# A change to a kernel

A Trainium2 kernel in Tile. Each change is traced through the code before it is run; then its result is given, and at the end why.

## The inputs

From the reference program:

~~~python
D_MODEL = 1024
BATCH = 1
SEQ = 1024
DEPTH = 1
DEC_BATCH = 8
DEC_SEQ = 4
PAST_LEN = 8192
PAGE_SIZE = 128
D_MIX = D_MODEL
D_SSD = D_MIX // 2
SSD_HEAD_DIM = 64
SSD_HEADS = D_SSD // SSD_HEAD_DIM
SSD_GROUPS = 2
SSD_STATE = 128
SSD_CONV_W = 4
SSD_CHUNK = 128
SSD_CONV_DIM = D_SSD + 2 * SSD_GROUPS * SSD_STATE
D_S5 = D_MIX - D_SSD
S5_CH = 16
S5_GROUPS = D_S5 // S5_CH
S5_STATE = 64
S5_DT_MIN = 0.001
S5_DT_MAX = 0.1
SSD_DT_MIN = 0.001
SSD_DT_MAX = 0.1
D_FF = -(-8 * D_MODEL // (3 * 256)) * 256
IN_PROJ = D_SSD + SSD_CONV_DIM + SSD_HEADS + D_S5
N_ADA = 6
EPS = 1e-6
kernel_name = "hymba_ssd_s5_adaln_decode_step"
~~~

The reference program's inputs, by name, type and shape:

~~~text
x_prompt: float32 [1, 1024, 1024]
x_sample: float32 [8, 4, 1024]
c_prompt: float32 [1, 1024]
c_sample: float32 [8, 1024]
state_ssd: float32 [1, 8, 8, 64, 128]
state_conv: float32 [1, 8, 3, 1024]
state_s5_re: float32 [1, 8, 32, 64]
state_s5_im: float32 [1, 8, 32, 64]
w_ada: float32 [1, 1024, 6144]
b_ada: float32 [1, 6144]
norm1_g: float32 [1, 1024]
w_in: float32 [1, 1024, 2056]
conv_w: float32 [1, 4, 1024]
conv_b: float32 [1, 1024]
ssd_dt_bias: float32 [1, 8]
ssd_A_log: float32 [1, 8]
ssd_D: float32 [1, 8]
ssd_norm_g: float32 [1, 512]
s5_A_re: float32 [1, 32, 64]
s5_A_im: float32 [1, 32, 64]
s5_log_step: float32 [1, 32]
s5_B_re: float32 [1, 32, 64, 16]
s5_B_im: float32 [1, 32, 64, 16]
s5_C_re: float32 [1, 32, 16, 64]
s5_C_im: float32 [1, 32, 16, 64]
s5_D: float32 [1, 512]
w_glu: float32 [1, 512, 512]
b_glu: float32 [1, 512]
w_out: float32 [1, 1024, 1024]
norm2_g: float32 [1, 1024]
w_ffn_gate: float32 [1, 1024, 2816]
w_ffn_up: float32 [1, 1024, 2816]
w_ffn_down: float32 [1, 2816, 1024]
w_ada_f: float32 [1024, 2048]
b_ada_f: float32 [2048]
normf_g: float32 [1024]
~~~

## The kernel

This version passes the check below. Parts that the changes do not touch are left out, as marked.

~~~python
import numpy as np
import concourse.bass as bass
from concourse import mybir
F32 = mybir.dt.float32
F32R = mybir.dt.float32r
I32 = mybir.dt.int32
AF = mybir.ActivationFunctionType
ALU = mybir.AluOpType
# ... lines 9 to 16 stand in the diff
               ("mgt", 128), ("dmask", 16), ("same", 8), ("scmask", 64)):
    CST[_n] = (_o, _w)
    _o += _w
    if _n == "msgt":
        CST1 = _o
# ... lines 22 to 34 left out
MAN = {mybir.EngineType.PE}
MAN0 = {mybir.EngineType.PE, mybir.EngineType.DVE, mybir.EngineType.Activation, mybir.EngineType.Pool}
def build(tc, nc, A, O):
    V, S, G, T, SY = nc.vector, nc.scalar, nc.gpsimd, nc.tensor, nc.sync
    mult, add, sub = ALU.mult, ALU.add, ALU.subtract
    uid = [0]
    def nm(p):
        uid[0] += 1
        return f"{p}_{uid[0]}"
    stack = []
    def pool(name, side="left", **k):
        p = tc.tile_pool(name=name, bufs=k.pop("bufs", 1), side=side, **k)
        h = p.__enter__()
        stack.append((name, p))
        return h
    def close(name):
        for i in range(len(stack) - 1, -1, -1):
            if stack[i][0] == name:
                stack.pop(i)[1].__exit__(None, None, None)
                return
    cp = pool("const")
    st = pool("stream")
    ub = pool("ub")
# ... lines 58 to 65 left out
    drp = pool("dram", space=DRAM)
# ... lines 67 to 69 left out
    def dma(o, i):
        if anchor[0] is None:
            return SY.dma_start(o, i)
        with tc.issue_after(anchor[0].ins):
            return SY.dma_start(o, i)
    def tl(p, shape, tag, dt=F32, bufs=1):
        return p.tile(shape, dt, tag=tag, name=nm(tag), bufs=bufs)
    def ps(shape=(128, 512)):
        return phase["pool"].tile(list(shape), F32, tag="ps", name=nm("ps"), bufs=phase["ps"])
    def psm():
        return phase["pool"].tile([128, 512], F32, tag="mm", name=nm("mm"), bufs=phase["mm"])
    def tt(e, o, a, b, op):
        e.tensor_tensor(o, a, b, op)
    def ts(o, a, s1, s2=None, o0=mult, o1=add, e=None):
        if s2 is None:
            (e or V).tensor_scalar(o, a, s1, None, o0)
        else:
            (e or V).tensor_scalar(o, a, s1, s2, o0, o1)
    def stt(o, a, s, b, o0, o1):
        V.scalar_tensor_tensor(o, a, s, b, o0, o1)
    def act(o, a, f, bias=0.0, scale=1.0):
        S.activation(o, a, f, bias=bias, scale=scale)
    def mm(o, l, r, start=True, stop=True):
        T.matmul(o, l, r, start=start, stop=stop)
# ... lines 94 to 97 left out
    C = {n: cst[:, o:o + w] if o < CST1 else cst2[:, o - CST1:o - CST1 + w] for n, (o, w) in CST.items()}
    P = {n: par[:, o:o + w] if o < PAR1 else par2[:, o - PAR1:o - PAR1 + w] for n, (o, w) in PAR.items()}
    ones = tl(cp, [128, 128], "ones")
    V.memset(ones, 1.0)
    ident = C["ident"]
    c1 = tl(cp, [128, 64], "c1")
    cs = tl(cp, [128, 8, 32], "cs")
    mod = tl(cp, [128, 64, 9], "mod")
    def raw_tile():
        return tl(st, [128, 2048], "raw", bufs=2)
    def split_h(raw, h, e, to=None):
        hi, lo = to or [tl(st, [128, 1024], t, F32R, bufs=2) for t in ("wh", "wl")]
        r = raw[:, 1024 * h:1024 * h + 1024]
        act(hi, r, AF.Copy)
        tt(e, lo, r, hi.bitcast(F32), sub)
        return hi, lo
    def split_w(raw, lo_eng):
        return [split_h(raw, h, lo_eng[h] if type(lo_eng) is tuple else lo_eng) for h in range(2)]
    def pair(src, lo_eng=G):
        raw = raw_tile()
        dma(raw, src)
        return split_w(raw, lo_eng)
    def group(o, wk, rk, mid=None):
        n = len(wk)
        for s in range(3):
            for k in range(n):
                if mid and n * s + k in mid:
                    mid[n * s + k]()
                w = wk[k][1 if s == 2 else 0]
                r = rk[k][1 if s == 1 else 0]
                mm(o, w, r, start=(s == 0 and k == 0), stop=(s == 2 and k == n - 1))
    def ada_load(m0, n, p, tag, bufs):
        raw = tl(p, [128, 1024 * n], tag, bufs=bufs).rearrange("p (k c) -> p k c", k=8)
        ld = dma(raw, A["w_ada"][m0 // 2].rearrange("p (k c) -> p k c", c=256)[:, :, 128 * (m0 % 2):128 * (m0 % 2 + n)])
        return raw, ld
    def ada_mm(raw, n, pt="pa"):
        pa = pap.tile([128, 512], F32, tag=pt, name=nm("pa"), bufs=1)
# ... lines 135 to 152 left out
    def ada(m0, n, p, tag, bufs, pt="pa"):
        raw, ld = ada_load(m0, n, p, tag, bufs)
        ada_fin(m0, n, *ada_mm(raw, n, pt))
        return ld
    ada_next = [16]
    def ada_more(n):
        for _ in range(n):
            if ada_next[0] < 64:
                ada(ada_next[0], 1, st, "arw", 1)
                ada_next[0] += 1
    ada_raw = [None]
    ada_open = [None]
    def ada_a():
        m = ada_next[0]
        if ada_raw[0] is not None:
            ada_open[0] = (m, 1) + ada_mm(ada_raw[0], 1)
            m = ada_next[0] = m + 1
        ada_raw[0] = ada_load(m, 1, st, "arw", 1)[0] if m < 64 else None
    def ada_b():
        ada_fin(*ada_open[0])
# ... lines 173 to 182 stand in the diff
        if table:
            act(t, ms, AF.Sqrt)
            V.reciprocal(y, t)
        else:
            V.tensor_scalar(it, ms.bitcast(I32), 1, None, ALU.logical_shift_right)
            yield
            V.tensor_scalar(it, it, -1, 0x5F3759DF, mult, add)
            yield
        for r in (2,) if table else range(3):
# ... lines 192 to 197 left out
    def root_table(src):
        dm = tl(cp, [128, 1], "dm")
        act(dm, src, AF.Square)
        act(dm, dm, AF.Sqrt)
    def nbt(pt="nb"):
        return pap.tile([128, 512], F32, tag=pt, name=nm("nb"), bufs=1)
    def rstd(accs, w, pt, table=False):
        p1, rs, n, steps = rstd_steps(accs, w, pt, table)
        for _ in steps:
            pass
        return p1, rs, n
    def rstd_steps(accs, w, pt, table=False):
        p1 = nbt(pt)
# ... lines 211 to 215 left out
        rs = tl(cp, [128, 4], "rs", bufs=2)[:, 0:n]
        return p1, rs, n, rsqrt_steps(rs, p1[:, 384:384 + 2 * n].rearrange("p (c z) -> p c z", z=2)[:, :, 0], n,
                                      1.0 / 1024, table)
    def spread(p1, rs, n):
        for c in range(n):
            mm(p1[:, 128 * c:128 * c + 128], rs[:, c:c + 1].to_broadcast([128, 128]), ident)
        return p1
    def norm_mod(b, k, d, x, rstd, ia, ib, w):
        wp = w if b < 2 else 256
        stt(d[:, 0:wp], x[:, 0:wp], mod[:, ia + k, 0:1], rstd[:, 0:wp], mult, mult)
        if b == 2:
            a = mod[:, ia + k, 1:9].unsqueeze(2).to_broadcast([128, 8, 4])
            bb = mod[:, ib + k, 1:9].unsqueeze(2).to_broadcast([128, 8, 4])
            dv = d[:, 256:288].rearrange("p (b l) -> p b l", l=4)
# ... lines 230 to 232 left out
    def bias_hl(b, k, d, ib, hi, lo, w, full, e):
        wp = w if b < 2 else 256
# ... lines 235 to 242 left out
    def sq_acc(acc, src, w, first, e, p=None, bufs=2):
# ... lines 244 to 251 left out
    def ub_tiles(b):
        w = BL[b][1]
        return (tl(ub, [128, 8, w], f"uh{b}", F32R), tl(ub, [128, 8, w], f"ul{b}", F32R))
# ... lines 255 to 260 left out
        raw = tl(xp, [128, 2048], "araw", bufs=3).rearrange("p (k c) -> p k c", k=8)
# ... lines 262 to 268 left out
        c0, w = BL[b]
# ... lines 270 to 303 left out
        c0, w = BL[b]
# ... lines 305 to 308 left out
        wp = BL[b][1] if b < 2 else 256
# ... lines 310 to 322 left out
    og = {}
    def u_mm(b, k):
        w = BL[b][1]
        for hh, p in ((0, 0), (0, 2), (1, 0), (1, 2), (0, 1), (1, 1)):
# ... lines 327 to 335 left out
        c0, w = BL[b]
# ... lines 337 to 347 left out
        rs = tl(cp, [128, 9], "rs", bufs=2)[:, 0:3 * n]
# ... lines 349 to 356 left out
        rb = tl(xp, [128, w], f"rb{b}")
        act(rb, PQ[b][:, 0:w], AF.Copy)
        RB.append(rb)
        og[1, b] = ps()
    def warm(n):
        for _ in range(n):
            mm(og[0, 2][:, 0:128], ones, ones)
    def wk8(w):
        return [(w[0][:, 128 * k:128 * k + 128], w[1][:, 128 * k:128 * k + 128]) for k in range(8)]
# ... lines 366 to 371 left out
    U = [ub_tiles(b) for b in range(3)]
    dtraw = tl(cp, [128, 9, 8], "dtraw")
    with tc.manual_schedule(engines=MAN0):
# ... lines 375 to 387 left out
        rs = stat_r(0, 2)
# ... lines 389 to 422 left out
        rs = stat_r(2, 1)
# ... lines 424 to 463 left out
    og = [og[hh, b] for hh in range(2) for b in range(3)]
    ws = pair(A["w_in"][1], V)
# ... lines 466 to 485 left out
    tmp = tl(st, [128, 1024], "arw")
# ... lines 487 to 514 left out
    p1 = nbt("pa")
# ... lines 516 to 529 left out
    ta, tb, tn = s16("ta"), s16("tb"), s16("tn")
# ... lines 531 to 547 left out
    step, mag, th = s16("step"), s16("mag"), s16("th")
# ... lines 549 to 585 left out
    def cmul(e, ore, oim, ar, ai, br, bi, t1, t2, conj=False):
# ... lines 587 to 655 left out
        t0 = 4 * q
# ... lines 657 to 689 left out
        for g2 in range(2):
# ... lines 691 to 696 left out
        ks = tl(s5, [128, 240], "ks")
# ... lines 698 to 719 left out
        t0 = 4 * q
# ... lines 721 to 735 left out
        t1, t2 = tl(s5, sq3, "tp1"), tl(s5, sq3, "tp2")
        g2 = tl(s5, [128, 2, 4, 128], "g2", bufs=2)
# ... lines 738 to 815 left out
        for b, (c0, wd) in enumerate(BL):
# ... lines 817 to 831 left out
    ws = pair(A["w_in"][2], G)
# ... lines 833 to 842 left out
    for i in range(4):
        ws = pair(A["w_in"][4 + i], G)
        for h in range(2):
            xst = conv_tile((4, 5, 6, 7, 0, 1, 2, 3)[2 * i + h], ws[h])
            ada_more(2)
    dma(O["convp"], convp)
    dma(O["convs"], convs)
    close("s5")
# ... lines 851 to 859 stand in the diff
    def z_unit(h, b):
        c0, wd = BL[b]
        o = in_group(ws[h], b)
        act(yT[:, 2 + h, c0:c0 + wd], o[:, 0:wd], AF.Copy)
    ST = {}
    def ct(c, shape, tag, bufs):
        if c == 8:
            return tl(sd, shape, tag + "8")
        return tl(sd, shape, tag, bufs=bufs)
# ... lines 869 to 888 left out
    def ssd_a(c):
# ... lines 890 to 911 left out
        rows = [slice(0, n)] if c < 8 else [slice(32 * j, 32 * j + 32) for j in range(4)]
# ... lines 913 to 1014 left out
    def smp_state(q, js):
# ... lines 1016 to 1018 left out
        for g in range(2):
            for j in js:
                r = slice(32 * j, 32 * j + 32)
                mm(pst[j][:, 256 * g:256 * g + 256], Bm[r, g],
                   s["Xd"][r, 4 * g:4 * g + 4].rearrange("p h q -> p (h q)"))
        for j in js:
# ... lines 1025 to 1051 stand in the diff
    ts(bg2, P["b_glu"], 0.5)
# ... lines 1053 to 1073 stand in the diff
            for i in range(2):
                sq_acc(acc, yT[:, 2 * g + i, c0:c0 + w], w, i == 0, V)
            GN[b].append(acc)
    def gn_stat(b):
        p1 = nbt()
        for g in range(2):
            for c in range(3):
                i = 6 * g + 2 * c
                mm(p1[:, 384 + i:385 + i], GN[b][g][:, 128 * c:128 * c + 128], ones[:, 0:1])
        rs = tl(gl, [128, 6], "grs", bufs=2)
# ... lines 1084 to 1102 stand in the diff
    PG, PV = [G] * 4, [G, V, G, V]
    with tc.manual_schedule(engines=MAN):
        ada_a()
        glu_load(0)
        z_unit(0, 0)
# ... lines 1108 to 1114 left out
        dma(yT[:, 0:2, :], zd.rearrange("m p t -> p m t"))
        smp_load(0)
        ssd_a(1)
        h = ssd_b(0, None)
        ssd_a(8)
        smp_out(0)
# ... lines 1121 to 1126 stand in the diff
        glu_in(0)
        ssd_yd(8)
        h = ssd_b(1, h)
        ssd_a(2)
        ssd_r(3, PV)
        glu_in(1)
        ada_a()
        ada_b()
# ... lines 1135 to 1168 left out
        gn_out(0, 0)
        h = ssd_b(5, h)
        gn_sq(1)
        glus(wg, 2)
        gn_out(0, 1)
        glus(wg, 2)
        ada_a()
        ssd_a(7)
# ... lines 1177 to 1192 stand in the diff
    ada_more(40 - ada_next[0])
    close("sd")
# ... lines 1195 to 1494 stand in the diff
            s5p=(128, 2, 16), s5s=(128, 2, 16, 8))
def pack(I):
    f = np.float32
    I = {k: np.asarray(v) for k, v in I.items()}
    A = {}
    x = np.concatenate([I["x_prompt"][0], I["x_sample"].reshape(32, 1024)], 0)
    A["xT"] = x.T.reshape(8, 128, 1056)
    wa = np.concatenate([I["w_ada"][0], I["w_ada_f"]], 1)
    A["w_ada"] = wa.reshape(8, 128, 32, 256).transpose(2, 1, 0, 3).reshape(32, 128, 2048)
    def tiles(w, kt):
        n = w.shape[1] // 128
        t = w.reshape(kt, 128, n, 128).transpose(2, 1, 0, 3).reshape(n, 128, kt * 128)
        return t
    def pairs(t):
        n = t.shape[0] // 2
        return t.reshape(n, 2, 128, t.shape[2]).transpose(0, 2, 1, 3).reshape(n, 128, -1)
    wi = I["w_in"][0]
    wt = np.concatenate([wi[:, 1544:2056], wi[:, 0:512], wi[:, 1024:1536], wi[:, 512:1024]], 1)
    A["w_in"] = pairs(tiles(wt, 8))
    wd = np.zeros((1024, 32), f)
# ... lines 1515 to 1529 stand in the diff
        a = a.reshape(16, 2, 64, *r)
        return np.moveaxis(a, 0, 2).reshape(128, 16, *r)
    A["s5bc"] = np.stack([gp(I["s5_B_re"][0]), gp(I["s5_B_im"][0]),
                          gp(I["s5_C_re"][0].transpose(0, 2, 1)), gp(I["s5_C_im"][0].transpose(0, 2, 1))], 1)
    A["s5v"] = np.concatenate([gp(I["s5_A_re"][0]), gp(I["s5_A_im"][0]),
                               gp(np.broadcast_to(I["s5_log_step"][0][:, None], (32, 64)))], 1)
    def col(v):
        return v.reshape(-1, 128).T
# ... lines 1538 to 1577 left out
def unpack(R):
    y = R["yT"].reshape(1024, 1056).T
    yp = np.ascontiguousarray(y[:1024]).reshape(1, 1024, 1024)
# ... lines 1581 to 1592 left out
    return tuple(np.ascontiguousarray(a) for a in o)
def kernel(**inputs):
# ... lines 1595 to 1599 left out
    A = {n: nc.dram_tensor(n, a.shape, F32, kind="ExternalInput").ap() for n, a in arrays.items()}
    O = {n: nc.dram_tensor(n, s, F32, kind="ExternalOutput").ap() for n, s in OUTS.items()}
# ... lines 1602 to 1605 left out
~~~

## The check

Each version is built for the chip and then run in the instruction-level simulator with its race detector on. The run must end, and the outputs must be finite and agree with the reference within bounds. A version can fail by a data race, a semaphore race, a deadlock, NaN or inf, wrong values, a read of memory that it has not written, or a refusal by the build. The simulator fills memory that was never written with NaN and refuses most reads of bytes that still belong to an earlier tile. Tile gives a tile its slot at its first write; tiles of one tag take their slots in the order in which the code first writes them, while other ready work may be reordered; a deadlock over slots is found when the kernel is built. The race detector takes semaphore waits and drains, with what follows from them, as order. Queue order serves between TensorE's matmuls and transposes, except in the row-tile case below; on another engine it does not order a compute instruction's write after an earlier compute instruction's read, whatever the distance. It also counts as data races, when nothing orders them, two engines on one PSUM bank and 32-partition quadrant, reads included; two matmuls from different row tiles of one tiling mode into one bank and quadrant; and two Pool instructions in which different Q7 cores both read or both write the same 16 partitions, the cores being counted from each operand's start partition. A wait on an engine's compute instruction covers its earlier compute instructions. Most reads of SBUF or PSUM bytes last written under another tensor's name are refused, padding included.

## Change 1, to the kernel above

~~~diff
--- before.py
+++ after.py
@@ -9,8 +9,8 @@
 PSUM = bass.MemoryType.PSUM
 DRAM = bass.MemoryType.DRAM
 BL = ((0, 384), (384, 384), (768, 288))
-NF = 22
-GROUPS = (4, 4, 4, 3, 3, 4)
+NB = 264
+NP = 11
 CST = {}
 _o = 0
 for _n, _w in (("ident", 128), ("mle", 128), ("sel", 9), ("smq", 2), ("msle", 32), ("msgt", 32),
@@ -173,10 +173,10 @@
     def rsqrt(o, ssq, n, scale, table=False):
         for _ in rsqrt_steps(o, ssq, n, scale, table):
             pass
-    def rsqrt_steps(o, ssq, n, scale, table=False):
-        ms = tl(cp, [128, 9], "rq_m", bufs=2)[:, 0:n]
-        t = tl(cp, [128, 9], "rq_t", bufs=2)[:, 0:n]
-        it = tl(cp, [128, 9], "rq_i", I32, bufs=2)[:, 0:n]
+    def rsqrt_steps(o, ssq, n, scale, table=False, rows=128):
+        ms = tl(cp, [128, 9], "rq_m", bufs=2)[0:rows, 0:n]
+        t = tl(cp, [128, 9], "rq_t", bufs=2)[0:rows, 0:n]
+        it = tl(cp, [128, 9], "rq_i", I32, bufs=2)[0:rows, 0:n]
         ts(ms, ssq, scale, 1e-6, mult, add)
         yield
         y = it.bitcast(F32)
@@ -851,9 +851,9 @@
     close("s5c")
     close("cv")
     psum_phase("2", 2, 4)
-    yp = pool("yp")
+    yp = pool("yp", side="right")
     yT = tl(yp, [128, 4, 1056], "yT")
-    gl = pool("gl")
+    gl = pool("gl", side="right")
     sd = pool("sd", side="right")
     xadv = xad.rearrange("m p t -> p m t")
     ws = pair(A["w_in"][3], G)
@@ -1025,27 +1025,29 @@
             hb = HS.pop(4 * q + j)
             tt(V, hb, hb, pst[j], add)
             dma(O["ssds"][4 * q + j], hb)
-    MX = [ub_tiles(b) for b in range(3)]
-    def natural(gq, b):
-        n = 48 if b < 2 else 32
-        return gq[:, :, 8 + 48 * b:8 + 48 * b + n].rearrange("p i n -> p n i")
+    MXT = {}
+    def mix_tiles():
+        close("ub")
+        mxp = pool("mx")
+        for h in range(2):
+            for k in range(8):
+                for n in range(2):
+                    MXT[h, k, n] = tl(mxp, [128, 528], f"m{h}{k}{n}", F32R)
+        return mxp
+    def mx(h, k, b):
+        return MXT[h, k, b // 2][:, NB * (b % 2):NB * (b % 2) + NB]
     def glu_load(q):
         GQ[q] = tl(gl, [128, 8, 136], "gq")
         dma(GQ[q], ygd[128 * q:128 * q + 128])
     GQ = {}
     def glu_in(q):
         gq = GQ.pop(q)
-        for b in range(3):
-            wp = 384 if b < 2 else 256
-            mh, ml_ = MX[b]
-            parts = [(natural(gq, b), slice(0, wp), 8)]
-            if b == 2:
-                parts.append((gq[:, 0:4, 0:8].rearrange("p l n -> p n l"), slice(256, 288), 4))
-            for src, sl, r in parts:
-                hi = mh[:, q, sl].rearrange("p (n r) -> p n r", r=r)
-                lo = ml_[:, q, sl].rearrange("p (n r) -> p n r", r=r)
-                act(hi, src, AF.Copy)
-                tt(G, lo, src, hi.bitcast(F32), sub)
+        for n, c0, c1, part in ((0, 0, 528, gq[:, :, 8:74]), (1, 0, 496, gq[:, :, 74:136]),
+                                (1, 496, 528, gq[:, 0:4, 0:8])):
+            src = part.rearrange("p i n -> p n i")
+            hi, lo = (MXT[h, q, n][:, c0:c1].rearrange("p (n r) -> p n r", r=src.shape[2]) for h in range(2))
+            act(hi, src, AF.Copy)
+            tt(G, lo, src, hi.bitcast(F32), sub)
         if q < 3:
             glu_load(q + 1)
     bg2 = tl(cp, [128, 4], "bg2")
@@ -1053,21 +1055,20 @@
     def glu_unit(wg, m, b):
         wv = [(wg[m // 2][0][:, 512 * (m % 2) + 128 * k:512 * (m % 2) + 128 * k + 128],
                wg[m // 2][1][:, 512 * (m % 2) + 128 * k:512 * (m % 2) + 128 * k + 128]) for k in range(4)]
-        c0, w = BL[b]
-        mh, ml_ = MX[b]
+        w = NB
         o = psm()
-        group(o[:, 0:w], wv, [(mh[:, k, :], ml_[:, k, :]) for k in range(4)])
+        group(o[:, 0:w], wv, [(mx(0, k, b), mx(1, k, b)) for k in range(4)])
         sg = tl(gl, [128, 384], "sg", bufs=2)[:, 0:w]
         act(sg, o[:, 0:w], AF.Tanh, bias=bg2[:, m:m + 1], scale=0.5)
         act(sg, sg, AF.Copy, 0.5, 0.5)
         gf = tl(gl, [128, 384], "gf", bufs=2)[:, 0:w]
-        tt(V, gf, mh[:, m, :].bitcast(F32), ml_[:, m, :].bitcast(F32), add)
+        tt(V, gf, mx(0, m, b).bitcast(F32), mx(1, m, b).bitcast(F32), add)
         tt(V, gf, gf, sg, mult)
-        act(mh[:, 4 + m, :], gf, AF.Copy)
-        tt(G, ml_[:, 4 + m, :], gf, mh[:, 4 + m, :].bitcast(F32), sub)
+        act(mx(0, 4 + m, b), gf, AF.Copy)
+        tt(G, mx(1, 4 + m, b), gf, mx(0, 4 + m, b).bitcast(F32), sub)
     GN = {}
     def gn_sq(b):
-        c0, w = BL[b]
+        c0, w = NB * b, NB
         GN[b] = []
         for g in range(2):
             acc = tl(gl, [128, 384], "gac", bufs=2)
@@ -1084,19 +1085,19 @@
         rsqrt(rs, p1[:, 384:396].rearrange("p (c z) -> p c z", z=2)[:, :, 0], 6, 1.0 / 256)
         GN[b] = rs
     def gn_out(b, g):
-        c0, w = BL[b]
-        mh, ml_ = MX[b]
+        c0, w = NB * b, NB
         rs = GN[b]
         pb = nbt()
         for c in range(3):
-            mm(pb[:, 128 * c:128 * c + 128], rs[:, 3 * g + c:3 * g + c + 1].to_broadcast([128, 128]), ident)
+            n = min(128, w - 128 * c)
+            mm(pb[:, 128 * c:128 * c + n], rs[:, 3 * g + c:3 * g + c + 1].to_broadcast([128, 128]), ident[:, 0:n])
         for i in range(2):
             m = 2 * g + i
             gf = tl(gl, [128, 384], "gf", bufs=2)[:, 0:w]
             stt(gf, yT[:, m, c0:c0 + w], P["norm_g"][:, m:m + 1], pb[:, 0:w], mult, mult)
-            act(mh[:, m, :], gf, AF.Copy)
-            tt(G, ml_[:, m, :], gf, mh[:, m, :].bitcast(F32), sub)
-    GU = [(m, b) for b in range(3) for m in range(4)]
+            act(mx(0, m, b), gf, AF.Copy)
+            tt(G, mx(1, m, b), gf, mx(0, m, b).bitcast(F32), sub)
+    GU = [(m, b) for b in range(4) for m in range(4)]
     def glus(wg, n):
         for _ in range(n):
             glu_unit(wg, *GU.pop(0))
@@ -1121,6 +1122,7 @@
         z_unit(1, 1)
         ssd_r(2, PV)
         z_unit(1, 2)
+        mxp = mix_tiles()
         wg = pair(A["w_glu"])
         act(yT[:, 2:4, :], yT[:, 2:4, :], AF.Silu)
         y_gate(0, HS.pop("Ec"))
@@ -1177,16 +1179,22 @@
         gn_stat(1)
         ada_b()
         h = ssd_b(6, h)
+        gn_sq(2)
         ada_a()
         glus(wg, 4)
         ada_b()
         h = ssd_b(7, h)
+        gn_sq(3)
+        gn_stat(2)
         gn_out(1, 1)
         gn_out(1, 0)
-    gn_sq(2)
-    gn_stat(2)
-    gn_out(2, 0)
-    gn_out(2, 1)
+        glus(wg, 2)
+        gn_stat(3)
+        gn_out(2, 0)
+        gn_out(2, 1)
+        glus(wg, 2)
+        gn_out(3, 0)
+        gn_out(3, 1)
     dma(O["ssdp"], h)
     ada_next[0] += 1
     ada_fin(ada_next[0] - 1, 1, *ada_mm(ada_raw[0], 1))
@@ -1195,300 +1203,393 @@
     close("gl")
     close("yp")
     psum_phase("3", 6, 0)
-    x2p = pool("x2", side="right")
-    x2 = tl(x2p, [128, 8, 1056], "x2")
-    acc2 = [tl(x2p, [128, 384], "acc2", bufs=4) for b in range(3)]
-    def residual(o, m, b, ig, c0=None, w=None):
-        if c0 is None:
-            c0, w = BL[b]
-        wp = w if b < 2 else 256
-        d = x2[:, m, c0:c0 + wp]
-        stt(d, o[:, 0:wp], mod[:, ig + m, 0:1], d, mult, add)
-        if b == 2:
-            tmp = tl(x2p, [128, 8, 4], "rtmp", bufs=2)
-            tt(V, tmp, o[:, 256:288].rearrange("p (b l) -> p b l", l=4),
-               mod[:, ig + m, 1:9].unsqueeze(2).to_broadcast([128, 8, 4]), mult)
-            ds_ = x2[:, m, 1024:1056].rearrange("p (b l) -> p b l", l=4)
+    vb0 = pool("vb0")
+    x2p1 = pool("x2p1")
+    x2p0 = pool("x2p0")
+    hpA = pool("hpA", side="right")
+    x2 = [tl(p, [128, 8, 528], "x2") for p in (x2p0, x2p1)]
+    acc2 = [tl(x2p1, [128, NB], f"acc{b}") for b in range(4)]
+    x2d = drp.tile([128, 8, 1056], F32, tag="x2d", name="x2d")
+    hd = {(p, n): drp.tile([128, NB * NP], F32, tag=f"hd{p}{n}", name=f"hd{p}{n}") for p in range(1, 8) for n in range(2)}
+    wd = [drp.tile([4, 128, 128 * NP], F32, tag=f"wd{q}", name=f"wd{q}") for q in range(4)]
+    def residual(o, m, b):
+        n, c0 = b // 2, NB * (b % 2)
+        wp = NB if b < 3 else 232
+        d = x2[n][:, m, c0:c0 + wp]
+        stt(d, o[:, 0:wp], mod[:, 16 + m, 0:1], d, mult, add)
+        if b == 3:
+            tmp = tl(x2p1, [128, 8, 4], "rtmp", bufs=2)
+            tt(V, tmp, o[:, 232:264].rearrange("p (b l) -> p b l", l=4),
+               mod[:, 16 + m, 1:9].unsqueeze(2).to_broadcast([128, 8, 4]), mult)
+            ds_ = x2[1][:, m, 496:528].rearrange("p (b l) -> p b l", l=4)
             tt(V, ds_, ds_, tmp, add)
-    def out_group(w, m, b):
-        c0, wd = BL[b]
+    def square(acc, src, first):
+        if first:
+            act(acc, src, AF.Square)
+        else:
+            sq = tl(cp, [128, 384], "sq", bufs=2)[:, 0:NB]
+            act(sq, src, AF.Square)
+            tt(V, acc, acc, sq, add)
+    def out_group(w, m, b, mid=None):
         o = psm()
-        group(o[:, 0:wd], wk8(w), [(MX[b][0][:, k, :], MX[b][1][:, k, :]) for k in range(8)])
-        residual(o, m, b, 16)
-        sq_acc(acc2[b], x2[:, m, c0:c0 + wd], wd, m == 0, V)
-    hp = pool("hp")
-    VV = []
-    def norm2_a(b, k):
-        c0, w = BL[b]
-        if k % 2 == 0:
-            N2[b, k // 2] = tl(hp, [128, 1056], ("hh", "hl")[k // 2 % 2], F32, bufs=5)
-        t = N2[b, k // 2][:, 384 * (k % 2):384 * (k % 2) + w]
-        norm_mod(b, k, t, x2[:, k, c0:c0 + w], Q[b], 32, 24, w)
-    def norm2(b, k):
-        c0, w = BL[b]
-        if k == 0:
-            VV.append(ub_tiles(b))
-        for j in range(k + 2 if k else 0, min(k + 2, 7) + 1):
-            norm2_a(b, j)
-        t = N2[b, k // 2][:, 384 * (k % 2):384 * (k % 2) + w]
-        bias_hl(b, k, t, 24, VV[b][0][:, k, :], VV[b][1][:, k, :], w, b == 2 or k % 4 != 3, G)
-    def gate_mm(w, b, mid=None):
-        o = psm()
-        group(o[:, 0:BL[b][1]], wk8(w), [(VV[b][0][:, k, :], VV[b][1][:, k, :]) for k in range(8)], mid)
-        return o
-    def gated(og, ou, hh_, hl_, b):
-        c0, w = BL[b]
-        sg = tl(hp, [128, 384], "sgt", bufs=2)[:, 0:w]
-        act(sg, og[:, 0:w], AF.Silu)
-        tt(V, sg, sg, ou[:, 0:w], mult)
-        act(hh_[:, c0:c0 + w], sg, AF.Copy)
-        tt(V, hl_[:, c0:c0 + w], sg, hh_[:, c0:c0 + w].bitcast(F32), sub)
-    N2 = {}
-    Q = [None] * 3
+        group(o[:, 0:NB], wk8(w), [(mx(0, k, b), mx(1, k, b)) for k in range(8)], mid)
+        residual(o, m, b)
+        n = b // 2
+        square(acc2[b], x2[n][:, m, NB * (b % 2):NB * (b % 2) + NB], m == 0)
+        if b % 2:
+            dma(x2d[:, m, 528 * n:528 * n + 528], x2[n][:, m, :])
+    def stat(accs, p1, i, table):
+        for e, acc in enumerate(accs):
+            for c in range(3):
+                q = i + 6 * e + 2 * c
+                mm(p1[0:88, q:q + 1], acc[:, 88 * c:88 * c + 88], ones[:, 0:1])
+        n = 3 * len(accs)
+        rs = tl(cp, [128, 9], "rs", bufs=2)[0:88, 0:n]
+        return rs, rsqrt_steps(rs, p1[0:88, i:i + 2 * n].rearrange("p (c z) -> p c z", z=2)[:, :, 0], n, 1.0 / 1024, table, 88)
+    def flat(rs, e, pb):
+        for c in range(3):
+            mm(pb[:, 88 * c:88 * c + 88], rs[:, 3 * e + c:3 * e + c + 1].to_broadcast([88, 128]), ident[0:88, 0:88])
+    PL = [[(mxp, f"m{h}{k}{n}") for k in range(8) for h in range(2)] for n in range(2)]
+    PL[0] = [(vb0, f"v{i}") for i in range(12)] + PL[0]
+    PLACE = {}
+    VF = [{}, {}]
+    def place(at, dt=F32R):
+        return at[0].tile([128, 2, NB], dt, tag=at[1], name=nm(at[1]), bufs=1)
+    def norm2(n, rb):
+        x = x2[n]
+        wp = 528 if n == 0 else 496
+        for kh in range(2):
+            for e in range(2):
+                d = x[:, 4 * kh:4 * kh + 4, NB * e:NB * e + NB]
+                tt(V, d, d, rb[e][:, 0:NB].unsqueeze(1).to_broadcast([128, 4, NB]), mult)
+            for k in range(4 * kh, 4 * kh + 4):
+                d = x[:, k, 0:wp]
+                if k % 2:
+                    act(d, d, AF.Identity, bias=mod[:, 24 + k, 0:1], scale=mod[:, 32 + k, 0:1])
+                else:
+                    ts(d, d, mod[:, 32 + k, 0:1], mod[:, 24 + k, 0:1])
+            if n:
+                dv = x[:, 4 * kh:4 * kh + 4, 496:528].rearrange("p k (b l) -> p k b l", l=4)
+                for q, op in ((32, mult), (24, add)):
+                    tt(V, dv, dv, mod[:, q + 4 * kh:q + 4 * kh + 4, 1:9].unsqueeze(3).to_broadcast([128, 4, 8, 4]), op)
+        b11, b12, b21, b22 = (x[:, 4 * kh:4 * kh + 4, NB * e:NB * e + NB] for kh in range(2) for e in range(2))
+        def form(p, src, e):
+            PLACE[n, p] = PL[n][0:4]
+            del PL[n][0:4]
+            VF[n][p] = []
+            for h in range(2):
+                s = src[:, 2 * h:2 * h + 2]
+                hi, lo = (place(PLACE[n, p][2 * h + i]) for i in range(2))
+                act(hi, s, AF.Copy)
+                tt(e, lo, s, hi.bitcast(F32), sub)
+                VF[n][p] += [(hi[:, i], lo[:, i]) for i in range(2)]
+        form(1, b11, V)
+        tt(V, b11, b12, b11, sub)
+        tt(V, b12, b22, b12, sub)
+        form(3, b22, G)
+        tt(V, b22, b22, b11, sub)
+        form(6, b22, V)
+        form(5, b11, G)
+        form(2, b21, V)
+        form(7, b12, G)
+        tt(V, b21, b21, b22, sub)
+        form(4, b21, V)
+    ORD = (1, 6, 5, 2, 7, 4, 3)
+    OPEN = (1, 6, 5, 4)
+    BANK = {1: 1, 2: 1, 6: 6, 7: 6, 5: 5, 3: 5, 4: 4}
+    WS = [(st, "wh", 2), (st, "wl", 2), (st, "wh", 2), (st, "wl", 2), (hpA, "wf", 1)]
+    wsi = [0]
+    def wslot():
+        p, t, n = WS[wsi[0] % len(WS)]
+        wsi[0] += 1
+        return tl(p, [128, 1024], t, F32R, bufs=n)
+    def product(o, wv, xv, first, mid=None):
+        n = len(wv)
+        for s in range(3):
+            for k in range(n):
+                if mid and n * s + k in mid:
+                    mid[n * s + k]()
+                T.matmul(o, wv[k][1 if s == 2 else 0], xv[k][1 if s == 1 else 0], start=first and s == 0 and k == 0,
+                         stop=(s == 2 and k == n - 1), skip_group_check=True)
+    def gu_forms(j, mat):
+        raw = raw_tile()
+        dma(raw, A["w_gu"][j, mat])
+        a11, a12, a21, a22 = (raw[:, 512 * q:512 * q + 512] for q in range(4))
+        sm = tl(st, [128, 1024], "arw")
+        a, c = sm[:, 0:512], sm[:, 512:1024]
+        F = {}
+        def form(p, src):
+            t = wslot()
+            hi, lo = t[:, 0:512], t[:, 512:1024]
+            act(hi, src, AF.Copy)
+            tt(G, lo, src, hi.bitcast(F32), sub)
+            F[p] = [(hi[:, 128 * k:128 * k + 128], lo[:, 128 * k:128 * k + 128]) for k in range(4)]
+        form(1, a11)
+        tt(V, a, a21, a22, add)
+        tt(V, c, a, a11, sub)
+        form(6, c)
+        form(5, a)
+        form(2, a12)
+        tt(V, a, a11, a21, sub)
+        form(7, a)
+        form(4, a22)
+        tt(V, c, a12, c, sub)
+        form(3, c)
+        return F
+    HB = [{}, {}]
+    def gt(p, t, n):
+        return tl(p, [128, NB], f"{t}{n}")
+    def hid(j, p, n, t):
+        dma(hd[p, n][:, NB * j:NB * j + NB], t)
+    def post(j, mat, p, n):
+        s = HB[n]
+        o = s[BANK[p]][:, 0:NB]
+        q = "gu"[mat]
+        if p == 1:
+            s["X"] = gt(hpA, q + "x", n)
+            act(s["X"], o, AF.Copy)
+        elif p == 6:
+            s["U"] = gt(hpA, q + "u", n)
+            tt(V, s["U"], s["X"], o, add)
+        elif p == 2:
+            if mat == 0:
+                s["h11"] = gt(hpA, "g1", n)
+                act(s["h11"], o, AF.Silu)
+            else:
+                tt(V, s["h11"], s["h11"], o, mult)
+                hid(j, 1, n, s["h11"])
+        elif p == 7:
+            tt(V, s["X"], s["X"], o, add)
+            e = gt(hpA, "g2" if mat == 0 else "ue", n)
+            tt(V, e, s["X"], s[5][:, 0:NB], add)
+            if mat == 0:
+                s["h22"] = e
+                act(e, e, AF.Silu)
+            else:
+                tt(V, s["h22"], s["h22"], e, mult)
+                hid(j, 3, n, s["h22"])
+        elif p == 4:
+            x = s["X"]
+            tt(V, x, x, o, add)
+            if mat == 0:
+                s["h21"] = x
+                act(x, x, AF.Silu)
+            else:
+                tt(V, s["h21"], s["h21"], x, mult)
+                hid(j, 2, n, s["h21"])
+        elif p == 3:
+            u = s["U"]
+            tt(V, u, u, o, add)
+            if mat == 0:
+                s["h12"] = u
+                act(u, u, AF.Silu)
+                return
+            h11, h12, h21, h22 = (s[t] for t in ("h11", "h12", "h21", "h22"))
+            tt(V, h12, h12, u, mult)
+            t1, t2, t4 = (gt(hpB, t, n) for t in ("ta", "tb", "tc"))
+            tt(G, t1, h12, h11, sub)
+            hid(j, 5, n, t1)
+            tt(G, h12, h22, h12, sub)
+            hid(j, 7, n, h12)
+            tt(G, t2, h22, t1, sub)
+            hid(j, 6, n, t2)
+            tt(G, t4, h21, t2, sub)
+            hid(j, 4, n, t4)
+    def gu(j, mat, ns, F, mids={}):
+        for p in ORD:
+            for n in ns:
+                if p in OPEN:
+                    HB[n][p] = psm()
+                product(HB[n][BANK[p]][:, 0:NB], F[p], VF[n][p], p in OPEN, mids.get((p, n)))
+                post(j, mat, p, n)
+    def dn_sums(j):
+        raw = raw_tile()
+        dma(raw.rearrange("p (q c) -> p q c", q=16), A["w_dn"].rearrange("q p c -> p q c")[:, :, 128 * j:128 * j + 128])
+        a11, a12, a21, a22 = (raw[:, 512 * q:512 * q + 512] for q in range(4))
+        sm = tl(st, [128, 1024], "arw")
+        a, c = sm[:, 0:512], sm[:, 512:1024]
+        tt(V, a, a21, a22, add)
+        tt(V, c, a, a11, sub)
+        tt(V, a21, a11, a21, sub)
+        tt(V, a12, a12, c, sub)
+        for q, t in enumerate((a, c, a21, a12)):
+            dma(wd[q].rearrange("m p c -> p m c")[:, :, 128 * j:128 * j + 128], t.rearrange("p (m c) -> p m c", m=4))
     anchor[0] = xst
-    for i in range(4):
-        ws = pair(A["w_out"][i])
-        for hh in range(2):
-            dma(x2[:, 2 * i + hh, :], A["xT"][2 * i + hh])
-        if i < 3:
-            for b in range(3):
-                for hh in range(2):
-                    out_group(ws[hh], 2 * i + hh, b)
-    raw = raw_tile()
-    dma(raw, A["w_gu"][0])
-    with tc.manual_schedule(engines=MAN0):
-        hh_ = tl(hp, [128, 1056], "hh", F32R, bufs=5)
-        hl_ = tl(hp, [128, 1056], "hl", F32R, bufs=5)
-        def stat(b):
-            Q[b] = rstd_steps([acc2[b]], BL[b][1], ("nb", "pa")[b % 2], True)
-        def step(b, n):
-            for _ in range(n):
-                next(Q[b][3], None) if type(Q[b]) is tuple else 0
-        def flat(b):
-            Q[b] = spread(*Q[b][:3])
-        def last(hh, b, mid=None):
-            o = psm()
-            group(o[:, 0:BL[b][1]], wk8(ws[hh]), [(MX[b][0][:, k, :], MX[b][1][:, k, :]) for k in range(8)], mid)
-            return o
-        def sqr(hh, b):
-            c0, wd = BL[b]
-            SQ[b] = tl(cp, [128, 384], "sq", bufs=2)
-            act(SQ[b][:, 0:wd], x2[:, 6 + hh, c0:c0 + wd], AF.Square)
-        def addsq(b):
-            wd = BL[b][1]
-            tt(V, acc2[b][:, 0:wd], acc2[b][:, 0:wd], SQ[b][:, 0:wd], add)
-        def res(o, hh, b):
-            residual(o, 6 + hh, b, 16)
-        SQ = {}
-        root_table(x2[:, 0, 0:1])
-        o = last(0, 0)
-        res(o, 0, 0)
-        sqr(0, 0)
-        addsq(0)
-        o = last(1, 0)
-        res(o, 1, 0)
-        sqr(1, 0)
-        addsq(0)
-        oa = last(0, 1, {13: lambda: (stat(0), step(0, 99)), 20: lambda: flat(0)})
-        ob = last(1, 1, {})
-        wgt = split_h(raw, 0, G, [tl(hp, [128, 1056], t, F32R, bufs=5)[:, 0:1024] for t in ("hh", "hl")])
-        norm2(0, 0)
-        res(oa, 0, 1)
-        sqr(0, 1)
-        norm2(0, 1)
-        addsq(1)
-        norm2(0, 2)
-        norm2(0, 3)
-        res(ob, 1, 1)
-        sqr(1, 1)
-        norm2(0, 4)
-        addsq(1)
-        oc = last(0, 2, {20: lambda: stat(1)})
-        norm2(0, 5)
-        step(1, 2)
-        wup = split_h(raw, 1, G)
-        0
-        norm2(0, 6)
-        step(1, 99)
-        od = last(1, 2, {8: lambda: flat(1)})
-        0
-        res(oc, 0, 2)
-        sqr(0, 2)
-        norm2(0, 7)
-        0
-        addsq(2)
-        og = gate_mm(wgt, 0)
-        norm2(1, 0)
-        norm2(1, 1)
-        res(od, 1, 2)
-        sqr(1, 2)
-        norm2(1, 2)
-        addsq(2)
-        ou = gate_mm(wup, 0, {8: lambda: stat(2)})
-        norm2(1, 3)
-        norm2(1, 4)
-        norm2(1, 5)
-        step(2, 2)
-        norm2(1, 6)
-        step(2, 99)
-        norm2(1, 7)
-        gated(og, ou, hh_, hl_, 0)
-        og = gate_mm(wgt, 1, {8: lambda: flat(2)})
-        ou = gate_mm(wup, 1)
-        for k in range(0, 8):
-            norm2(2, k)
-        gated(og, ou, hh_, hl_, 1)
-        og = gate_mm(wgt, 2)
-        ou = gate_mm(wup, 2)
-        gated(og, ou, hh_, hl_, 2)
-    yTv = O["yT"].rearrange("k p t -> p k t")
-    def final_mul(k, pb, rb, c0, w, on_g):
-        d = x2[:, k, c0:c0 + w]
-        if on_g:
-            tt(G, d, d, rb, mult)
-        else:
-            tt(V, d, d, pb[:, 0:w], mult)
-    def final_add(b, k, c0, w, on_v, nd):
-        wp = w if b < 2 else 256
-        d = x2[:, k, c0:c0 + w]
-        if on_v:
-            ts(d[:, 0:wp], d[:, 0:wp], mod[:, 56 + k, 0:1], mod[:, 48 + k, 0:1])
-        else:
-            act(d[:, 0:wp], d[:, 0:wp], AF.Identity, bias=mod[:, 48 + k, 0:1], scale=mod[:, 56 + k, 0:1])
-        if b == 2:
-            dv = d[:, 256:288].rearrange("p (b l) -> p b l", l=4)
-            for q, op in ((56, mult), (48, add)):
-                tt(V, dv, dv, mod[:, q + k, 1:9].unsqueeze(2).to_broadcast([128, 8, 4]), op)
-        if k % nd == nd - 1:
-            ks = slice(k + 1 - nd, k + 1)
-            dma(yTv[:, ks, c0:c0 + w], x2[:, ks, c0:c0 + w])
-    f0 = 0
-    for gi, gn in enumerate(GROUPS):
-        last = gi == len(GROUPS) - 1
-        hts = []
-        for f in range(f0, f0 + gn):
-            if f:
-                wgt, wup = pair(A["w_gu"][f])
-                hh_ = tl(hp, [128, 1056], "hh", F32R, bufs=5)
-                hl_ = tl(hp, [128, 1056], "hl", F32R, bufs=5)
-                for b in range(3):
-                    og = gate_mm(wgt, b)
-                    ou = gate_mm(wup, b)
-                    gated(og, ou, hh_, hl_, b)
-            hts.append((hh_, hl_))
-            ada_more(2 if f < 4 else 1)
-        f0 += gn
-        if last:
-            root_table(hts[-1][0][:, 1055:1056].bitcast(F32))
-            ws = []
-            spare = [t.rearrange("p k t -> p (k t)") for t in ub_tiles(0)]
-            for i in range(2):
-                raw = raw_tile()
-                dma(raw, A[f"w_dn{gi}"][:, 2048 * i:2048 * i + 2048])
-                for hh in range(2):
-                    q = 2 * i + hh
-                    if q < 2:
-                        hi, lo = (tl(st, [128, 1024], t, F32R, bufs=2) for t in ("wh", "wl"))
-                    else:
-                        hi, lo = (t[:, 1024 * (q - 2):1024 * (q - 2) + 1024] for t in spare)
-                    r = raw[:, 1024 * hh:1024 * hh + 1024]
-                    act(hi, r, AF.Copy)
-                    tt(G, lo, r, hi.bitcast(F32), sub)
-                    ws.append((hi, lo))
-            pieces = ((0, 0, 512), (2, 768, 288), (1, 512, 256))
-            on_g = ((0, 2, 4, 6, 7,), (0, 2, 4, 6, 7,), (1, 4, 6,))
-            on_v = ((), (2, 6,), (3, 5, 7,))
-            pend, nrm = None, {}
-            sqt = tl(ub, [128, 8, 384], "uh1").rearrange("p k t -> p (k t)").rearrange("p (m t) -> p m t", t=512)
-            acct = tl(ub, [128, 8, 384], "ul1").rearrange("p k t -> p (k t)").rearrange("p (m t) -> p m t", t=512)
-            rbt = tl(ub, [128, 8, 288], "uh2").rearrange("p k t -> p (k t)")
-            def norm_a():
-                i, accs, w = pend
-                nrm[i] = rstd(accs, w, ("nb", "pa")[i % 2], True)
-            def norm_b():
-                i, accs, w = pend
-                pb = spread(*nrm[i])
-                rb = rbt[:, 512 * i:512 * i + w]
-                act(rb, pb[:, 0:w], AF.Copy)
-                nrm[i] = pb, rb
-            def norm_m(k):
-                i, accs, w = pend
-                final_mul(k, *nrm[i], pieces[i][1], w, k in on_g[i])
-            def norm_o(k):
-                i, accs, w = pend
-                final_add(*pieces[i][:1], k, *pieces[i][1:], k in on_v[i], (1, 1, 2)[i])
-            with tc.manual_schedule(engines=MAN0):
-                for i, (b, c0, w) in enumerate(pieces):
-                    accs = [acct[:, 2 * i + e] for e in range(2)]
-                    adds = []
-                    hk = ((0, 2), (2, 4), (3, 5))[i]
-                    for m in range(8):
-                        wv = []
-                        for k in range(gn):
-                            q, o_ = divmod(128 * (gn * m + k), 1024)
-                            wv.append((ws[q][0][:, o_:o_ + 128], ws[q][1][:, o_:o_ + 128]))
-                        o = psm()
-                        group(o[:, 0:w], wv, [(x[0][:, c0:c0 + w], x[1][:, c0:c0 + w]) for x in hts])
-                        if pend and m == hk[0]:
-                            norm_a()
-                        if pend and m == hk[1]:
-                            norm_b()
-                        residual(o, m, b, 40, c0, w)
-                        xm = x2[:, m, c0:c0 + w]
-                        if m < 2:
-                            if w % 128:
-                                V.memset(accs[m][:, w:384], 0.0)
-                            act(accs[m][:, 0:w], xm, AF.Square)
-                        elif i == 2 and m >= 6:
-                            accs.append(sqt[:, m - 2])
-                            act(accs[-1][:, 0:w], xm, AF.Square)
-                        else:
-                            act(sqt[:, m - 2, 0:w], xm, AF.Square)
-                            adds.append((V if m % 2 else G, accs[m % 2][:, 0:w], sqt[:, m - 2, 0:w]))
-                        while len(adds) > (2 if m < 7 else 0):
-                            e, a, q = adds.pop(0)
-                            tt(e, a, a, q, add)
-                        if pend:
-                            for k in range(8):
-                                if ((9, 9, 9, 9, 9, 9, 9, 9), (4, 4, 4, 5, 5, 6, 6, 7), (5, 5, 6, 6, 7, 7, 9, 9))[i][k] == m:
-                                    norm_m(k)
-                            for k in range(8):
-                                if ((9, 9, 9, 9, 9, 9, 9, 9), (5, 5, 6, 6, 6, 7, 7, 7), (6, 6, 7, 7, 9, 9, 9, 9))[i][k] == m:
-                                    norm_o(k)
-                    if i == 2:
-                        for k in range(8):
-                            if ((9, 9, 9, 9, 9, 9, 9, 9), (4, 4, 4, 5, 5, 6, 6, 7), (5, 5, 6, 6, 7, 7, 9, 9))[i][k] > 7:
-                                norm_m(k)
-                        for k in (4, 5, 6, 7)[:0]:
-                            norm_o(k)
-                        old, pend = pend, (i, accs, w)
-                        norm_a()
-                        pend = old
-                        for k in (4, 5, 6, 7)[0:]:
-                            norm_o(k)
-                    pend = (i, accs, w)
-                norm_b()
-                for k in range(8):
-                    norm_m(k)
-                for k in (0, 1, 2, 3, 4, 5, 6, 7):
-                    norm_o(k)
-            break
+    Q = {}
+    with tc.manual_schedule(engines=MAN):
         for i in range(4):
+            ws = pair(A["w_out"][i])
+            for hh in range(2):
+                for n in range(2):
+                    dma(x2[n][:, 2 * i + hh, :], A["xT"][2 * i + hh][:, 528 * n:528 * n + 528])
+            if i < 3:
+                for b in range(4):
+                    for hh in range(2):
+                        out_group(ws[hh], 2 * i + hh, b)
+        root_table(x2[0][:, 0, 0:1])
+        def q_stat(n, table):
+            rb = [nbt("nb"), nbt("pa")]
+            rs, steps = stat(acc2[2 * n:2 * n + 2], rb[0], 384, table)
+            for _ in steps:
+                pass
+            Q[n] = rs, rb
+        def q_flat(n):
+            rs, rb = Q[n]
+            for e in range(2):
+                flat(rs, e, rb[e])
+            norm2(n, rb)
+        for b in range(2):
+            for hh in range(2):
+                out_group(ws[hh], 6 + hh, b)
+        out_group(ws[0], 6, 2, {22: lambda: q_stat(0, True)})
+        out_group(ws[1], 7, 2)
+        out_group(ws[0], 6, 3, {4: lambda: q_flat(0)})
+        out_group(ws[1], 7, 3)
+        close("x2p0")
+        vb1 = pool("vb1", side="right")
+        PL[1] += [(vb1, f"w{i}") for i in range(12)]
+        F = gu_forms(0, 0)
+        gu(0, 0, (0,), F, {(5, 0): {0: lambda: q_stat(1, False)}, (7, 0): {0: lambda: q_flat(1)}})
+        close("x2p1")
+        hpB = pool("hpB")
+        gu(0, 1, (0,), gu_forms(0, 1))
+        WS += [(hpB, "wg", 2)] * 2
+        for mat in range(2):
+            gu(0, mat, (1,), gu_forms(0, mat))
+        for j in range(1, NP):
+            for mat in range(2):
+                gu(j, mat, (0, 1), gu_forms(j, mat))
+            dn_sums(j - 1)
+            if j == NP - 1:
+                dn_sums(j)
+        DS = [at for p in (1, 6, 5, 4, 3) for n in range(2) for at in PLACE[n, p]]
+        dsi = [0]
+        RT = {}
+        for ab, q in (((1, 2), 2), ((1, 1), 2), ((2, 1), 7), ((2, 2), 7)):
+            for n in range(2):
+                at = PLACE[(0 if ab in ((1, 2), (2, 1)) else 1), q]
+                RT[ab + (n,)] = [place(at[2 * n + i], F32) for i in range(2)]
+        def tok(p, n):
+            out = []
+            for jj in range(6):
+                w = min(2, NP - 2 * jj)
+                hi, lo = (place(DS[(dsi[0] + i) % len(DS)]) for i in range(2))
+                dsi[0] += 2
+                t = tl(hpB, [128, 2, NB], "ts", bufs=4)[:, 0:w]
+                dma(t, hd[p, n][:, 528 * jj:528 * jj + NB * w].rearrange("p (w c) -> p w c", w=w))
+                act(hi[:, 0:w], t, AF.Copy)
+                tt(V, lo[:, 0:w], t, hi[:, 0:w].bitcast(F32), sub)
+                out += [(hi[:, i], lo[:, i]) for i in range(w)]
+            return out
+        def dn_form(p, mp, spare=False):
             raw = raw_tile()
-            dma(raw[:, 0:256 * gn], A[f"w_dn{gi}"][i])
-            hi = tl(st, [128, 1024], "wh", F32R, bufs=2)
-            lo = tl(st, [128, 1024], "wl", F32R, bufs=2)
-            act(hi[:, 0:256 * gn], raw[:, 0:256 * gn], AF.Copy)
-            tt(G, lo[:, 0:256 * gn], raw[:, 0:256 * gn], hi[:, 0:256 * gn].bitcast(F32), sub)
-            for hh in range(2):
-                m = 2 * i + hh
-                off = 128 * gn * hh
-                wv = [(hi[:, off + 128 * k:off + 128 * k + 128], lo[:, off + 128 * k:off + 128 * k + 128])
-                      for k in range(gn)]
-                for b, (c0, w) in enumerate(BL):
-                    o = psm()
-                    group(o[:, 0:w], wv, [(x[0][:, c0:c0 + w], x[1][:, c0:c0 + w]) for x in hts])
-                    residual(o, m, b, 40)
+            dma(raw[:, 0:128 * NP], {1: A["w_dn"][mp], 2: A["w_dn"][4 + mp], 4: A["w_dn"][12 + mp],
+                                     5: wd[0][mp], 6: wd[1][mp], 7: wd[2][mp], 3: wd[3][mp]}[p])
+            if spare:
+                parts = []
+                for c0 in range(0, 128 * NP, 512):
+                    hl = [place(DS[(dsi[0] + i) % len(DS)]).rearrange("p a c -> p (a c)") for i in range(2)]
+                    dsi[0] += 2
+                    w = min(512, 128 * NP - c0)
+                    parts.append((c0, w, hl[0][:, 0:w], hl[1][:, 0:w]))
+            else:
+                t0, t1, t2 = wslot(), wslot(), wslot()
+                parts = (0, 1024, t0, t1), (1024, 384, t2[:, 0:384], t2[:, 512:896])
+            out = []
+            for c0, w, hi, lo in parts:
+                act(hi, raw[:, c0:c0 + w], AF.Copy)
+                tt(G, lo, raw[:, c0:c0 + w], hi.bitcast(F32), sub)
+                out += [(hi[:, c:c + 128], lo[:, c:c + 128]) for c in range(0, w, 128)]
+            return out
+        accF = {}
+        xsi = [0]
+        def total(a, e, n, mp):
+            m, b = 2 * mp + a - 1, 2 * n + e - 1
+            r = RT[a, e, n][mp // 2][:, mp % 2]
+            xs = tl(hpA, [128, NB], ("ux0", "ux1", "uu0", "uu1")[xsi[0] % 4])
+            xsi[0] += 1
+            dma(xs, x2d[:, m, NB * b:NB * b + NB])
+            wp = NB if b < 3 else 232
+            stt(r[:, 0:wp], r[:, 0:wp], mod[:, 40 + m, 0:1], xs[:, 0:wp], mult, add)
+            if b == 3:
+                rv = r[:, 232:264].rearrange("p (b l) -> p b l", l=4)
+                tt(V, rv, rv, mod[:, 40 + m, 1:9].unsqueeze(2).to_broadcast([128, 8, 4]), mult)
+                tt(V, r[:, 232:264], r[:, 232:264], xs[:, 232:264], add)
+            first = b not in accF
+            if first:
+                accF[b] = tl(hpA, [128, NB], ("gx0", "gx1", "gu0", "gu1")[b])
+            square(accF[b], r, first)
+        def dpost(p, mp, n, o):
+            r = {ae: RT[ae + (n,)][mp // 2][:, mp % 2] for ae in ((1, 1), (1, 2), (2, 1), (2, 2))}
+            if p == 2:
+                act(r[1, 2], o, AF.Copy)
+            elif p == 2:
+                tt(V, r[1, 1], r[1, 2], o, add)
+                total(1, 1, n, mp)
+            elif p == 6:
+                tt(V, r[1, 2], r[1, 2], o, add)
+            elif p == 7:
+                tt(V, r[2, 1], r[1, 2], o, add)
+            elif p == 5:
+                tt(V, r[2, 2], r[2, 1], o, add)
+                tt(V, r[1, 2], r[1, 2], o, add)
+                total(2, 2, n, mp)
+            elif p == 3:
+                tt(V, r[1, 2], r[1, 2], o, add)
+                total(1, 2, n, mp)
+            else:
+                tt(V, r[2, 1], r[2, 1], o, add)
+                total(2, 1, n, mp)
+        yTv = O["yT"].rearrange("k p t -> p k t")
+        QF = {}
+        def f_stat(b):
+            p1 = nbt(("nb", "pa")[b // 2])
+            rs, steps = stat([accF[b]], p1, 384, True)
+            for _ in steps:
+                pass
+            QF[b] = rs, p1
+        def f_out(b):
+            rs, p1 = QF[b]
+            flat(rs, 0, p1)
+            n, e = b // 2, b % 2 + 1
+            wp = NB if b < 3 else 232
+            for a in (1, 2):
+                for h in range(2):
+                    t = RT[a, e, n][h]
+                    m0 = 4 * h + a - 1
+                    tt(V, t, t, p1[:, 0:NB].unsqueeze(1).to_broadcast([128, 2, NB]), mult)
+                    for i in range(2):
+                        m = m0 + 2 * i
+                        d = t[:, i, 0:wp]
+                        act(d, d, AF.Identity, bias=mod[:, 48 + m, 0:1], scale=mod[:, 56 + m, 0:1])
+                    if b == 3:
+                        dv = t[:, :, 232:264].rearrange("p k (b l) -> p k b l", l=4)
+                        for q, op in ((56, mult), (48, add)):
+                            tt(V, dv, dv, mod[:, q + m0:q + m0 + 3:2, 1:9].unsqueeze(3).to_broadcast([128, 2, 8, 4]), op)
+                    dma(yTv[:, m0:m0 + 3:2, NB * b:NB * b + NB], t)
+        ada_raw[0] = None
+        ada_a()
+        for p in (1, 2, 6, 7, 5, 3, 4):
+            xt = [tok(p, n) for n in range(2)]
+            last = p == 4
+            if p == 2:
+                root_table(RT[1, 2, 0][0][:, 0, 0:1])
+            wf = {}
+            for i in range(8):
+                mp, n = (i % 4, i // 4) if last else (i // 2, i % 2)
+                if mp not in wf:
+                    wf[mp] = dn_form(p, mp, last and mp > 1)
+                o = psm()[:, 0:NB]
+                mid = {}
+                if ada_next[0] < 64:
+                    mid = {4: ada_a, 20: ada_b}
+                elif last:
+                    mid = {2: {4: lambda: f_stat(1), 28: lambda: f_out(1)}, 3: {4: lambda: f_stat(3), 28: lambda: f_out(3)},
+                           4: {16: lambda: f_stat(0)}, 5: {4: lambda: f_out(0)}}.get(i)
+                product(o, wf[mp], xt[n], True, mid)
+                dpost(p, mp, n, o)
+        f_stat(2)
+        f_out(2)
     for n, p in reversed(stack):
         p.__exit__(None, None, None)
 OUTS = dict(yT=(8, 128, 1056), ssdp=(128, 512), ssds=(8, 128, 512), convp=(128, 8, 3), convs=(128, 8, 8, 3),
@@ -1515,15 +1616,10 @@
     wd[:, 0:8] = wi[:, 1536:1544]
     A["wdt"] = wd.reshape(8, 128, 32).transpose(1, 0, 2)
     A["w_out"] = pairs(tiles(I["w_out"][0], 8))
-    g, u = tiles(I["w_ffn_gate"][0], 8), tiles(I["w_ffn_up"][0], 8)
-    A["w_gu"] = np.concatenate([g, u], 2)
+    A["w_gu"] = np.stack([w.reshape(2, 4, 128, NP, 2, 128).transpose(3, 2, 4, 0, 1, 5).reshape(NP, 128, 2048)
+                          for w in (I["w_ffn_gate"][0], I["w_ffn_up"][0])], 1)
     A["w_glu"] = tiles(I["w_glu"][0], 4).transpose(1, 0, 2).reshape(128, 2048)
-    dn = I["w_ffn_down"][0]
-    f0 = 0
-    for gi, gn in enumerate(GROUPS):
-        t = tiles(dn[128 * f0:128 * (f0 + gn)], gn)
-        A[f"w_dn{gi}"] = pairs(t) if gi < len(GROUPS) - 1 else t.transpose(1, 0, 2).reshape(128, -1)
-        f0 += gn
+    A["w_dn"] = I["w_ffn_down"][0].reshape(NP, 2, 128, 4, 2, 128).transpose(4, 1, 3, 2, 0, 5).reshape(16, 128, 128 * NP)
     A["h0T"] = I["state_ssd"][0].transpose(0, 3, 1, 2).reshape(8, 128, 512)
     def gp(a):
         r = a.shape[2:]
~~~

### Trace

1. The hunks, in order.
 - Constants: `NF` and `GROUPS` give way to `NB = 264` and `NP = 11`.
 - `rsqrt_steps`: gains `rows` over the tags rq_m, rq_t and rq_i.
 - Pools yp and gl move to the right side.
 - MX becomes `MXT` in pool mx, 32 F32R tiles of 528 columns. `glu_unit`, `gn_sq` and `gn_out` work on four blocks of 264.
 - Schedule: `mix_tiles()` is called after `z_unit(1, 2)`, and the gn and glus calls are re-spread.
 - Tail: x2 is two tiles in x2p0 and x2p1. DRAM tiles x2d, hd and wd are new. Seven-product forms are added for the gate/up stage (`gu`) and the down stage (`dn_form`, `dpost`, `total`), then the final norm (`f_stat`, `f_out`).
 - `pack`: new layouts for w_gu and w_dn.

2. `glu_in` shapes. `gq[:, :, 8:74]` gives 66 x 8 = 528, `74:136` gives 62 x 8 = 496, and the sample part gives 8 x 4 = 32, columns 496 to 528. Together they fill 1056 columns, so every mx column for k = 0..3 is written. `mx(h, 3, 3)` is `MXT[h, 3, 1][:, 264:528]`. Closed.

3. Do the glu units run before `gn_out` overwrites their inputs? The old list had 12 units and the new one has 16; two added `glus(wg, 2)` supply the extra four. At `gn_out(2, 0)` 14 units have run (b = 0..2 complete plus two), and at `gn_out(3, 0)` all 16 have. Closed.

4. gac has 2 slots, and `gn_sq(3)` now comes before `gn_stat(2)`. Does the slot wait form a cycle? The release needs the `gn_stat(2)` matmuls on PE. Only PE is under `MAN`, and `gn_sq` puts nothing on PE. Those matmuls need `gn_sq(2)` and nothing of `gn_sq(3)`, so they can go ahead and free the slots. Tag grs holds blocks 1 and 2, and `gn_out(1, ..)` is written before `gn_stat(3)`. No cycle. The fill of columns 264 to 384 lies in `sq_acc`, whose lines are left out; `gn_out` reads `ident[:, 0:8]` for c = 2, which matches 264 - 256.

5. Pool order. Left: mx, vb0, x2p1, x2p0; `close("x2p0")` and then `close("x2p1")` come off the top in order, and hpB follows. Right: yp, gl, sd are closed in reverse, then hpA and vb1 open. Last readers: x2[0] is read by `q_flat(0)` before its close, and x2[1] and acc2 by `q_stat(1)` and `q_flat(1)` inside the first `gu`, before theirs. Closed.

6. Norm statistics. `stat` takes 88 columns of acc three times, 264 in all, into `p1[0:88, ..]`, at columns 384, 386, 388 and then 390, 392, 394. The rsqrt view is `[0:88]` by 6, matching `rows=88`. `flat` contracts 88 rows with `ident[0:88, 0:88]` and fills columns 0 to 263. The Trainium skill's PSUM page says `first_mm` clears bits and not data, so the sums at column 384 survive. Closed.

7. Norm2 placements. Seven forms of four tiles make 28. `PL[0]` has 12 + 16, and `PL[1]` has 16 + 12. The mx tiles of n = 0 are last read by out_group of blocks 0 and 1, which precede `q_flat(0)`. Closed.

8. PSUM in `gu` with two halves. P = 1, 6, 5 open six mm tiles, and the phase has six. P = 2 adds into bank 1 and `post` reads it, so p = 4 gets those two slots. P = 7 adds into 6, p = 3 into 5. Entry check: X = M1, U = M1 + M6, bank 1 = M1 + M2, X becomes M1 + M6 + M7, g2 = that + M5, X then takes M4, and U takes M5 + M3. That is consistent. The next j opens p = 1 in slots already read. Closed.

9. `hd` and `wd`. Each `hid(j, p, n, t)` is written for p = 1..7 and j = 0..10. `tok` reads 528 columns for jj = 0..4 and 264 at jj = 5, ending at 2904 = 264 x 11. `dn_sums` runs for j = 0..10. `w_dn` indexing is out half, in half, mp, so 12 + mp is a22. DS has 40 slots, `tok` takes 24 per p, and the last p adds 12 spare ones, 36. Closed.

10. RT tiles. `RT[ab + (n,)] = [place(at[2 * n + i], F32) ...]` takes new names in slots that held V forms 2 and 7. `place` writes nothing. Who writes each one first? The loop is `for p in (1, 2, 6, 7, 5, 3, 4)`. In `dpost` the branches read `if p == 2`, `elif p == 2`, then 6, 7, 5, 3, else. For p = 1, n = 0, mp = 0 none of the tests matches, so `else` runs: `tt(V, r[2, 1], r[2, 1], o, add)`.

11. Has `r[2, 1]` been written by then? Its only other writer is `tt(V, r[2, 1], r[1, 2], o, add)` at p = 7, three passes later. The F32 tile `RT[2, 1, 0][0]` has no write under its name, and its slot holds the bytes of form 7's F32R tile. The first trip of the down stage therefore reads another tile's data on every schedule.

12. Does a later line cover it? No. At p = 2 the second `elif p == 2` is unreachable, so `r[1, 1]` is never written and `total(1, 1, ..)` never runs. `root_table(RT[1, 2, 0][0][:, 0, 0:1])` at p = 2 also reads a tile that no line has written so far. Had values been compared, M1 would be missing from all sums.

13. Remaining places. In `f_out`, `RT[1, e, n]` for a = 1 and e = 1 is also read and never written. The `mod` slices with step 2, m0 to m0 + 3, give two entries for `[128, 2, 8, 4]`. The scratch `ux0`, `gx0` tags reuse [128, 264] tiles of `gu` whose readers are earlier. Nothing there fails earlier.

14. Weighing. The unwritten read of `r[2, 1]` in the first p = 1 `dpost` is certain and comes before any output comparison. The wrong sums lie behind it. No race, cycle or illegal operand was found ahead of it in the printed lines. The forecast is a refused read of bytes that still belong to an earlier tile.

Verdict before the run: it reads memory that it has not written, or goes out of bounds (chance of passing: 2 in 100).

### Result

The version read memory that it had not written, or went out of bounds.

~~~text
RuntimeError: Attempt to read data for sbuf tensor m020_1586_11987 (id: 1138) accessed memory that's potentially conflicting with
  - m020_489_3822 (line 76, 
~~~

## Trying a fix

Steps 10 to 12 found it: `dpost` tests `p == 2` twice, leaving p = 1 to `else`. `m020_1586` is, by `PL[0]`'s order, `RT[1, 2, 0][0]`, read unwritten by `root_table`; line 76 belongs to the earlier `m020_489`. The message is cut there.

~~~diff
--- before.py
+++ after.py
@@ -1522,5 +1522,5 @@
         def dpost(p, mp, n, o):
             r = {ae: RT[ae + (n,)][mp // 2][:, mp % 2] for ae in ((1, 1), (1, 2), (2, 1), (2, 2))}
-            if p == 2:
+            if p == 1:
                 act(r[1, 2], o, AF.Copy)
             elif p == 2:
~~~

Pass 1 now writes `r[1, 2]` before `root_table` reads it; pass 2 reaches `r[1, 1]`, and pass 7 writes `r[2, 1]` before pass 4 adds to it. The four sums recount correctly. The first `total` moves to pass 2, after eight calls of `ada_a` and `ada_b`. No tile is added. The remaining risk is a later fault or wrong values that the refused read hid. Chance of passing: 83 in 100.

The patched version passed the check.

The passing run confirms that the one test was the fault; by the code, the only read of `RT[1, 2, 0][0]` that stands before its first write is the one in `root_table`. The patched version was not run on a chip. The patch cures: it gives up no part of the change. In the forecast, "eight calls" leaves some out: in the down stage, before its first `total`, ten `ada_a` and nine `ada_b` calls are written, pass 2's first product included.

## Why change 1 failed

The check refuses most reads of SBUF or PSUM bytes last written under another tensor's name, and `place` only names a tile. Before the change the down stage added into `x2`, which held the residual stream, loaded in full by DMA from `A["xT"]`.

A chip would be harmed (not run): by the code M1 is lost from the output blocks and `total(1, 1, n, mp)` is skipped. The `root_table` read alone feeds only `dm`.

The trace in hindsight. The wrong `p == 2` test, found in steps 10 to 12, decided it. The read that the trace ranked first was `r[2, 1]`, tag m040; the message fits the `root_table` read, which step 12 gave second place.

Step 11, "Its only other writer": `total` and `f_out` also write it in place, though only after the add at p = 1 has read it. Step 12, "M1 would be missing from all sums": at p = 1 `total(2, 1, n, mp)` squares an `r` holding M1 into `accF`; M1 is missing from the output blocks. Its "`r[1, 1]` is never written" overlooks `f_out`, which writes it in place after reading it; so does step 13's "read and never written".

Steps 4 and 8 leaned partly on left-out lines, `sq_acc` and `psum_phase`. The patched version's pass bears out their conclusions for the simulator.

To carry over. When tiles get new names in old slots and a branch chain over product numbers fills them, match each number in the loop to one branch and find each tile's first write before every read, table-warming reads included.
